# A change to a kernel

A Trainium2 kernel in raw Bass. Each change is traced through the code before it is run; then its result is given, and at the end why.

## The inputs

From the reference program:

~~~python
D_MODEL = 2048
BATCH = 1
SEQ = 256
DEPTH = 1
DEC_BATCH = 8
DEC_SEQ = 1
PAST_LEN = 2048
PAGE_SIZE = 128
N_MEM = 256
CHUNK = 128
GMLP_GROUPS = 6
GMLP_GROUP_DIM = 128
GMLP_WIDTH = GMLP_GROUPS * GMLP_GROUP_DIM
POOL_WINDOWS = (2, 4, 8, 16)
POOL_GROUPS = len(POOL_WINDOWS)
POOL_GROUP_DIM = 192
POOL_WIDTH = POOL_GROUPS * POOL_GROUP_DIM
POOL_STATE = max(POOL_WINDOWS) - 1
XA_HEADS = 4
XA_HEAD_DIM = 128
XA_WIDTH = XA_HEADS * XA_HEAD_DIM
N_BRANCHES = 3
IN_WIDTH = 2 * GMLP_WIDTH + POOL_WIDTH + XA_WIDTH + N_BRANCHES * D_MODEL
SPLITS = (GMLP_WIDTH, 2 * GMLP_WIDTH, 2 * GMLP_WIDTH + POOL_WIDTH,
          2 * GMLP_WIDTH + POOL_WIDTH + XA_WIDTH)
N_EXPERT_GROUPS = 4
EXPERTS_PER_GROUP = 8
N_EXPERTS = N_EXPERT_GROUPS * EXPERTS_PER_GROUP
TOP_K = 2
D_EXPERT = 512
EPS = 1e-6
kernel_name = "hybrid_gmlp_pool_memxattn_hmoe_step"
_drawn_inputs = setup_inputs
def setup_inputs(seed: int = 0) -> dict:
    key = jax.random.key(seed)
    ks = iter(jax.random.split(key, 48))
    f32 = jnp.float32
    def nrm(shape, scale):
        return jax.random.normal(next(ks), shape, f32) * scale
    def gain(shape):
        return 1.0 + 0.05 * jax.random.normal(next(ks), shape, f32)
    G, E = N_EXPERT_GROUPS, EXPERTS_PER_GROUP
    return {
        "x_prompt": nrm((BATCH, SEQ, D_MODEL), 1.0),
        "x_sample": nrm((DEC_BATCH, DEC_SEQ, D_MODEL), 1.0),
        "mem_prompt": nrm((BATCH, N_MEM, D_MODEL), 1.0),
        "cache_mem_k": nrm((DEPTH, DEC_BATCH, N_MEM, XA_HEADS, XA_HEAD_DIM), 1.0),
        "cache_mem_v": nrm((DEPTH, DEC_BATCH, N_MEM, XA_HEADS, XA_HEAD_DIM), 1.0),
        "state_pool": nrm((DEPTH, DEC_BATCH, POOL_STATE, POOL_WIDTH), 1.0),
        "g_mix": gain((DEPTH, D_MODEL)),
        "w_in": nrm((DEPTH, D_MODEL, IN_WIDTH), D_MODEL ** -0.5),
        "ln_v_g": gain((DEPTH, GMLP_WIDTH)),
        "ln_v_b": nrm((DEPTH, GMLP_WIDTH), 0.02),
        "w_s": nrm((DEPTH, GMLP_GROUPS, CHUNK, CHUNK), CHUNK ** -0.5),
        "b_s": gain((DEPTH, GMLP_GROUPS, CHUNK)),
        "w_pool": nrm((DEPTH, POOL_GROUPS, POOL_GROUP_DIM, POOL_GROUP_DIM), POOL_GROUP_DIM ** -0.5),
        "pool_scale": gain((DEPTH, POOL_WIDTH)),
        "g_mem": gain((DEPTH, D_MODEL)),
        "w_mkv": nrm((DEPTH, D_MODEL, 2 * XA_WIDTH), D_MODEL ** -0.5),
        "w_br_a": nrm((DEPTH, GMLP_WIDTH, D_MODEL), GMLP_WIDTH ** -0.5),
        "w_br_b": nrm((DEPTH, POOL_WIDTH, D_MODEL), POOL_WIDTH ** -0.5),
        "w_br_c": nrm((DEPTH, XA_WIDTH, D_MODEL), XA_WIDTH ** -0.5),
        "w_o": nrm((DEPTH, D_MODEL, D_MODEL), D_MODEL ** -0.5),
        "g_ffn": gain((DEPTH, D_MODEL)),
        "w_rg": nrm((DEPTH, D_MODEL, G), D_MODEL ** -0.5),
        "b_rg": nrm((DEPTH, G), 0.01),
        "w_re": nrm((DEPTH, G, D_MODEL, E), D_MODEL ** -0.5),
        "b_re": nrm((DEPTH, G, E), 0.01),
        "w_gate": nrm((DEPTH, G, E, D_MODEL, D_EXPERT), D_MODEL ** -0.5),
        "w_up": nrm((DEPTH, G, E, D_MODEL, D_EXPERT), D_MODEL ** -0.5),
        "w_down": nrm((DEPTH, G, E, D_EXPERT, D_MODEL), D_EXPERT ** -0.5),
        "g_final": gain((D_MODEL,)),
    }
def setup_inputs(seed=0):
    import zlib
    import numpy as np
    out = dict(_drawn_inputs(seed))
    spreads = {}
    factors = {'ln_v_b': 2.935, 'b_re': 8.39}
    for name, (base, spread) in spreads.items():
        noise = np.random.default_rng([zlib.crc32(name.encode()), seed]).standard_normal(out[name].shape)
        drawn = base * np.exp(spread * noise) if base else spread * noise
        out[name] = __import__('jax').numpy.asarray(drawn.astype(out[name].dtype))
    for name, factor in factors.items():
        out[name] = (out[name] * factor).astype(out[name].dtype)
    return out
~~~

## The kernel

This version passes the check below. Parts that the changes do not touch are left out, as marked.

~~~python
import concourse.bass as bass
from concourse import mybir
from contextlib import ExitStack
F32 = mybir.dt.float32
F32R = mybir.dt.float32r
I32 = mybir.dt.int32
ALU = mybir.AluOpType
ACT = mybir.ActivationFunctionType
AX = mybir.AxisListType
P = 128
D = 2048
KT = D // P
TP, TS = 256, 8
T = TP + TS
TILES = ((0, P), (P, P), (TP, TS))
# ... lines 16 to 18 left out
BW = GG * P
# ... lines 20 to 24 left out
NX = NG * NE
DE = 512
EPS = 1e-6
SCALE = float(DH) ** -0.5
CAP = 32
EPR = 4
ROUNDS = NX // EPR
CHUNK = 4096
CC = CHUNK // KT
# ... lines 34 to 38 left out
Z_COLS = (768, 1024, 1280, 2304, 2560, 1536, 1792, 2048, 0, 256, 512)
GATE_COL = 2816
# ... lines 41 to 51 stand in the diff
    _n += count
    return _n - count
# ... lines 54 to 72 left out
A_LT = _span(1)
A_POS = _span(1)
A_E = _n
AUX, TURN = 5, 4
# ... lines 77 to 83 stand in the diff
POOL_IN = ((0, 1), (0, 1, 2), (1, 2), (3, 4), (3, 4, 5), (4, 5))
N_PB = sum(len(ks) for ks in POOL_IN)
def branch_kernel(nc, io, outs):
    (x_prompt, x_sample, x_cols, mem_prompt, mem_cols, k_cols, cache_v, state_cols, gain_cols, dense_units, ln_v_g, ln_v_b,
     w_s_cols, b_s, pool_blocks, pool_scale, w_rg, b_rg, w_re, b_re, expert_chunks, g_final) = io
    (y_prompt, y_sample, new_k, new_v, new_st_p, new_st_s, new_gv) = outs
    ctx = ExitStack()
    with ctx:
        def sb(name, n, dt=F32):
            return ctx.enter_context(nc.sbuf_tensor(name, [P, n], dt))
        def sem(name):
            return ctx.enter_context(nc.semaphore(name))
        arena = -(-nc.sbuf_base // 32) * 32
        ring = sb("ring", 4 * CHUNK + P)
        x_all = sb("x_all", 3 * D)
        trunk = sb("trunk", 3 * KT * T)
        side = sb("side", 17424)
        ident = sb("ident", P)
        small = sb("small", 304)
        npass_i = sb("npass_i", 1, I32)
        bank = [ctx.enter_context(nc.psum_tensor(f"bank{i}", [P, 512], F32)) for i in range(8)]
        def view(t, at, *dims):
            n = 1
            for d in dims:
                n *= d
            v = t[:, at:at + n]
            if len(dims) == 1:
                return v
            names = "abc"[:len(dims)]
            pat = f"p ({' '.join(names)}) -> p {' '.join(names)}"
            return v.rearrange(pat, **dict(zip(names, dims)))
# ... lines 115 to 125 left out
        at = 0
        xs_rows, squares = view(side, 0, D), view(side, D, D)
# ... lines 128 to 132 left out
        gp = view(side, 2 * 3 * T, 4, T)
        hcol = view(side, 0, HRING, T)
# ... lines 135 to 141 stand in the diff
        diag = view(side, at + 1024, 5, P)
        Pp = [[view(side, at + b * 512 + t * NM, NM) for t in range(2)] for b in range(2)]
# ... lines 144 to 187 left out
        three = [mg_hi_f, mg_lo_f, split_part("xn_hi", TRUNK0, KT * T),
                 split_part("br_hi", SIDE0 + 4096, KT * T), split_part("br_lo", SIDE0 + 4096 + KT * T, KT * T),
                 split_part("xn_lo", CHUNK, KT * T)]
        mg_hi, mg_lo, xn_hi, br_hi, br_lo, xn_lo = [v.rearrange("p (j t) -> p j t", j=KT) for v in three]
        mem_hi = split_part("mem_hi", TRUNK0 + KT * T, KT * NM).rearrange("p (j t) -> p j t", j=KT)
        mem_lo = split_part("mem_lo", TRUNK0 + 2 * KT * T, KT * NM).rearrange("p (j t) -> p j t", j=KT)
# ... lines 194 to 205 stand in the diff
        at += 192
        far = view(side, at, 3, NX)
# ... lines 208 to 233 left out
        thr2 = view(side, at, 9)
# ... lines 235 to 241 stand in the diff
        at += 108
        pos = view(side, at, 3, NX + EPR)
# ... lines 244 to 246 left out
        assert at <= 4096 + 2 * KT * T
        at = 12544 + CHUNK
        wr = view(side, at, KT, 36)
# ... lines 250 to 262 stand in the diff
        gains, gmixc, gmemc, gffnr = view(small, 0, 48), view(small, 0, KT), view(small, 16, KT), view(small, 32, KT)
# ... lines 264 to 276 left out
        dg = view(small, 88, GG, TS)
        rc = view(small, 136, 4, 16)
# ... lines 279 to 285 stand in the diff
            sem("dg0_ready"), sem("xn_done"), sem("xn_hi_done"), sem("xn_ready"), sem("kt_ready"))
        gcol_in, const_in, ln_in, pool_in = sem("gcol_in"), sem("const_in"), sem("ln_in"), sem("pool_w_in")
        state_in, router_in, gfin_in = sem("state_in"), sem("router_in"), sem("gfin_in")
        cache_in = [sem(f"cache{i}_in") for i in range(6)]
        kv_out, gv_out, st_out, y_out = sem("kv_out"), sem("gv_out"), sem("st_out"), sem("y_out")
        z_ready, z_done = sem("z_ready"), sem("z_done")
        aux_ready, aux_done = sem("aux_ready"), sem("aux_done")
        br_ready, merged = sem("br_ready"), sem("merged")
        id_ok, pool_chain, rc_ok = sem("id_ok"), sem("pool_chain"), sem("rc_ok")
        act_chain, dve_chain = sem("act_chain"), sem("dve_chain")
        mem_sqrt, x_sqrt, ln_var, ln_sqrt = sem("mem_sqrt"), sem("x_sqrt"), sem("ln_var"), sem("ln_sqrt")
        ss_zero = sem("ss_zero")
        ln_done, negm_ready, exp_done = sem("ln_done"), sem("negm_ready"), sem("exp_done")
        ck_used, cv_used = sem("ck_used"), sem("cv_used")
        diff_ready, pad_ok = sem("diff_ready"), sem("pad_ok")
        s_ready, dg_ready = sem("s_ready"), sem("dg_ready")
        merge_step = sem("merge_step")
        sq_blk, h_var, h_sqrt, hsq_ready, rows_last, wr_ok, lt_ok, lgt_ready, hsq_done = (
            sem("sq_blk"), sem("h_var"), sem("h_sqrt"), sem("hsq_ready"), sem("rows_last"), sem("wr_ok"),
            sem("lt_ok"), sem("lgt_ready"), sem("hsq_done"))
        lg_ready, ht_ready, ht_done = sem("lg_ready"), sem("ht_ready"), sem("ht_done")
        pads_ok, qp_ready, u_used, ext_ready = sem("pads_ok"), sem("qp_ready"), sem("u_used"), sem("ext_ready")
        wsT_ok, zero_ok = sem("wsT_ok"), sem("zero_ok")
        raw_full = [sem("raw0_full"), sem("raw1_full")]
        hi_done, lo_done, br_split, br_hi_done = sem("hi_done"), sem("lo_done"), sem("br_split"), sem("br_hi_done")
        sp_step, xcol_in = sem("sp_step"), [sem("xcol0_in"), sem("xcol1_in")]
        lg_exp_in, lg_exp = sem("lg_exp_in"), sem("lg_exp")
        acc_ready, x_zero = sem("acc_ready"), sem("x_zero")
        tri_ok, sel_ready, np_ready = sem("tri_ok"), sem("sel_ready"), sem("np_ready")
# ... lines 315 to 321 stand in the diff
            return g * 64 + 16 * ((N_MKV + n) // 2 + 1)
# ... lines 323 to 329 stand in the diff
        def unit_load(sp, m, b):
# ... lines 331 to 333 left out
        def _(sp):
            def next_unit(m):
                if m >= 2:
                    sp.wait_ge(*lo_after(m - 2 - N_MKV))
                unit_load(sp, slice(m, m + 1), m % 2)
# ... lines 339 to 350 left out
            sp.dma_start(xs_rows[0:TS, :], x_sample[:, 0, :]).then_inc(x_in[1], 16)
# ... lines 352 to 359 left out
            for n in range(5 - N_MKV, N_Z + 2):
# ... lines 361 to 376 left out
                if n == 15:
                    values_load(2)
                    values_load(3)
                    sp.wait_ge(aux_ready, A_SS + 1)
# ... lines 381 to 386 left out
            with sp.Fori(0, N_GRP - 1) as g:
                for u in range(2, 10):
                    sp.wait_ge(*lo_after(N_Z + u - 2, g))
                    if u == 6:
                        sp.sem_inc(sp_step, 1)
# ... lines 392 to 405 stand in the diff
                    k = n - N_OUT
# ... lines 407 to 410 left out
                    if k >= 6 and k % 2 == 0:
# ... lines 412 to 417 stand in the diff
            sp.wait_ge(lg_ready, KT // 2 - 2)
            residual(KT - 2)
# ... lines 420 to 442 stand in the diff
                sp.wait_ge(y_final, i + 1)
                if i == 3:
                    sp.wait_ge(ya_final, 1)
                sp.dma_start(y_prompt[0, t * P:(t + 1) * P, cols], acc2[:, t, cols]).then_inc(y_out, 16)
            sp.wait_ge(y_final, 5)
            sp.wait_ge(ya_final, 2)
            sp.dma_start(y_sample[:, 0, :], acc(2, 0, D)).then_inc(y_out, 16)
            sp.wait_ge(y_out, 80)
        @block.gpsimd
        def _(pool):
            nc.gpsimd.memset(ident[:, :], 0.0).then_inc(pool_chain, 1)
            pool.wait_ge(pool_chain, 1)
# ... lines 455 to 460 stand in the diff
            row = lambda a, n: a.rearrange("(o n) -> o n", o=1).to_broadcast([n, a.shape[0]])
            pool.dma_start(wsT, w_s_cols).then_inc(const_in, 16)
            pool.dma_start(bs, b_s[0].rearrange("(o g) i -> o g i", o=1).to_broadcast([P, GG, P])).then_inc(const_in, 16)
            with nc.allow_non_contiguous_dma(reason="a few hundred words of per-channel constants"):
                pool.dma_start(pscale, pool_scale[0].rearrange("(k p) -> p k", p=P)).then_inc(const_in, 16)
                pool.dma_start(w00[0:TS, :], w_s_cols[0:1, :, 0].to_broadcast([TS, GG])).then_inc(const_in, 16)
# ... lines 467 to 483 left out
            pool.wait_ge(aux_ready, A_SO + 1)
            nc.gpsimd.memset(x[:, 2, :], 0.0).then_inc(x_zero, 1)
            pool.wait_ge(ln_done, 1)
            pool.dma_start(new_gv[0, :, 0, :], vN[0:TS, 2, :]).then_inc(gv_out, 16)
# ... lines 488 to 501 left out
            nc.gpsimd.tensor_tensor(wr, wr, gffnr.unsqueeze(2).to_broadcast([P, KT, 36]), ALU.mult).then_inc(wr_ok, 1)
            pool.wait_ge(br_ready, 2 * N_GRP)
# ... lines 504 to 509 stand in the diff
                           allow_small_or_imprecise_dtypes=True).then_inc(tri_ok, 1)
# ... lines 511 to 522 left out
            nc.gpsimd.memset(PwT, 0.0).then_inc(y_ready, 1)
# ... lines 524 to 527 left out
            pool.dma_start(x[S0:S0 + TS, 2, :], x[0:TS, 2, :]).then_inc(acc2_in, 16)
        @block.scalar
        def _(act):
            act.dma_start(gains, gain_cols).then_inc(gcol_in, 16)
            chain = [0]
            def link(ins):
                chain[0] += 1
                ins.then_inc(act_chain, 1)
                act.wait_ge(act_chain, chain[0])
# ... lines 537 to 539 left out
            def hi_piece(b, p):
                js = slice(p * KT // PIECES, (p + 1) * KT // PIECES)
                nc.scalar.activation(w_hi[b][:, js, :], raw[b][:, js, :], ACT.Copy).then_inc(hi_done, 1)
# ... lines 543 to 549 left out
            def mem_high(q):
                act.wait_ge(mem_in[q], 16)
                for j in range(4 * q, 4 * q + 4):
                    nc.scalar.activation(mem_hi[:, j, :], memT[:, j, :], ACT.Copy, scale=gmemc[:, j:j + 1]).then_inc(mem_hi_done, 1)
# ... lines 554 to 601 left out
            def exp_head(hd):
# ... lines 603 to 606 left out
                for t in range(2):
                    ins = nc.scalar.activation(Pp[hd % 2][t],
                                               ps[:, t * NM:(t + 1) * NM], ACT.Exp, bias=negm[:, hd, t:t + 1],
                                               scale=SCALE, accum_out=rs[:, hd, t:t + 1])
# ... lines 611 to 613 left out
            def exp_sample():
                act.wait_ge(negm_ready, 3)
                nc.scalar.activation(Ps, bank[2 + (A_SS + TURN) % AUX][:, 0:NM], ACT.Exp, bias=snegm,
                                     scale=SCALE, accum_out=srs).then_inc(exp_done, 1)
# ... lines 618 to 676 left out
            def branch_high(i):
                j0, j1 = BR_PARTS[i]
                nc.scalar.activation(br_hi[:, j0:j1, :], brT[:, j0:j1, :], ACT.Copy).then_inc(br_hi_done, 1)
# ... lines 680 to 699 left out
            nc.scalar.activation(lgT[64:64 + LG, :], bank[7][64:64 + LG, 0:T], ACT.Copy).then_inc(lgt_ready, 1)
            act.wait_ge(h_var, 1)
            nc.scalar.activation(rh, ssh, ACT.Sqrt, bias=eps_col).then_inc(h_sqrt, 1)
            act.wait_ge(aux_ready, A_O + KT)
            ps = bank[2 + (A_O + KT - 1 + TURN) % AUX]
            act.wait_ge(x_zero, 1)
            nc.scalar.activation(x[0:TS, 2, D - P:D], ps[0:TS, 2 * P:3 * P], ACT.Copy)
            nc.scalar.activation(x[:, 0:2, D - P:D], ps[:, 0:2 * P].rearrange("p (t c) -> p t c", t=2),
                                 ACT.Copy).then_inc(rows_last, 1)
# ... lines 709 to 713 left out
            for t in range(2):
                nc.scalar.activation(acc2[:, t, :], x[:, t, :], ACT.Copy).then_inc(acc_ready, 1)
            act.wait_ge(np_ready, 1)
            npass = act.value_load(npass_i[0:1, 0:1], min_val=1, max_val=9)
            with act.Fori(0, npass) as k:
                with act.Fori(0, ROUNDS) as r:
                    it = k * ROUNDS + r
                    act.wait_ge(e_used, it * CPR + (CREDIT + 8))
# ... lines 722 to 730 stand in the diff
                            if n == 3:
                                break
# ... lines 733 to 744 stand in the diff
                                     bias=ss_most[p0:p1, t:t + 1]).then_inc(f_sqrt, 1)
            act.wait_ge(f_rms, 2)
            nc.scalar.activation(acc2[:, 1, 1024:1536], acc2[:, 1, 1024:1536], ACT.Copy, scale=rx[:, 1:2]).then_inc(ya_final, 1)
            act.wait_ge(f_rms, 3)
            nc.scalar.activation(acc(2, 0, 1536), acc(2, 0, 1536), ACT.Copy, scale=rx[S0:S0 + TS, 2:3]).then_inc(ya_final, 1)
        @block.vector
        def _(dve):
            chain = [0]
            def link(ins):
                chain[0] += 1
                ins.then_inc(dve_chain, 1)
                dve.wait_ge(dve_chain, chain[0])
            def take(job):
                dve.wait_ge(aux_ready, job + 1)
# ... lines 759 to 763 left out
            V.memset(one_d, 1.0 / D).then_inc(pad_ok, 1)
            V.memset(eps_col, EPS).then_inc(ss_zero, 1)
            V.memset(small[:, 288:296], 1.0).then_inc(sq_done, 1)
            V.memset(rx, 1.0).then_inc(merged, 2)
            V.memset(rm, 1.0).then_inc(e_used, CREDIT)
# ... lines 769 to 779 left out
            def root_diag(root, i0, i1):
                link(V.reciprocal(r_all[:, i0:i1], r_all[:, i0:i1]))
                dve.wait_ge(id_ok, 1)
                for i in range(i0, i1):
                    V.tensor_scalar(diag[:, i, :], ident[:, :], r_all[:, i:i + 1], None, ALU.mult).then_inc(dg0_ready, 1)
# ... lines 785 to 1096 left out
            def slot_hot(e0, count):
                V.tensor_tensor(P01, pos[:, :, e0].unsqueeze(3).to_broadcast([P, 3, EPR, CAP]),
                                cidx.unsqueeze(1).unsqueeze(1).to_broadcast([P, 3, EPR, CAP]), ALU.is_equal).then_inc(p_step, 1)
                dve.wait_ge(p_step, count)
            def slot_weights(e0):
                V.tensor_tensor(Pw, P01, combx[:, :, e0].unsqueeze(3).to_broadcast([P, 3, EPR, CAP]), ALU.mult).then_inc(p_ready, 1)
# ... lines 1103 to 1110 left out
            def take_gather(q, base, job):
                dve.wait_ge(aux_ready, base + (A_E + job + 1))
                if q == 1:
                    V.tensor_copy(slot_rms, bank[7 - job % 2][:, 2 * P:2 * P + 1])
                V.tensor_tensor(xgT[:, 2 * q:2 * q + 2, :], bank[7 - job % 2][:, 0:2 * P].rearrange("p (j t) -> p j t", j=2),
                                gffnr[:, 2 * q:2 * q + 2].unsqueeze(2).to_broadcast([P, 2, P]), ALU.mult).then_inc(aux_done, 1)
# ... lines 1117 to 1126 left out
            for p1, t0, t1 in ((P, 0, 2), (TS, 2, 3)):
                n = t1 - t0
                hot = ohg[0:p1, t0:t1].unsqueeze(3).to_broadcast([p1, n, NG, NE])
                V.tensor_tensor(comb[0:p1, t0:t1], hot, esel[0:p1, t0:t1].unsqueeze(2).to_broadcast([p1, n, NG, NE]),
# ... lines 1131 to 1137 stand in the diff
            npass = dve.value_load(npass_i[0:1, 0:1], min_val=1, max_val=9)
            with dve.Fori(0, npass) as k:
                with dve.Fori(0, ROUNDS) as r:
                    it = k * ROUNDS + r
                    def add(n, job):
                        for t, (p0, p1, _, _) in enumerate(ACC):
                            dve.wait_ge(aux_ready, it * JPR + (A_E + job + t + 1))
                            xv = acc(t, n * 512, (n + 1) * 512)
                            V.tensor_tensor(xv, xv, bank[7 - (job + t) % 2][p0:p1, :], ALU.add).then_inc(aux_done, 1)
# ... lines 1147 to 1149 left out
                    dve.wait_ge(acc2_in, 16)
                    for t, (p0, p1, _, _) in enumerate(ACC):
                        dve.wait_ge(aux_ready, it * JPR + (A_E + JOB_LATE + t + 1))
                        V.tensor_copy(acc(t, 3 * 512, D), bank[2 + t][p0:p1, :]).then_inc(aux_done, 1)
                    dve.wait_ge(aux_ready, it * JPR + (A_E + JOB_PW + 1))
                    V.tensor_copy(PwT, bank[7 - JOB_PW % 2][:, 0:T]).then_inc(aux_done, 1)
                    slot_hot(bass.ds(r * EPR + EPR, EPR), k * (ROUNDS + 1) + (r + 2))
                    slot_weights(bass.ds(r * EPR + EPR, EPR))
                    dve.wait_ge(silu_done, it + 1)
                    dve.wait_ge(e_used, it * CPR + (CREDIT + 16))
                    V.scalar_tensor_tensor(out=h.rearrange("s j p -> s (j p)"), in0=bank[1][:, :], scalar=slot_rms, in1=hs,
                                           op0=ALU.mult, op1=ALU.mult).then_inc(h_ready, 1)
                    dve.wait_ge(aux_ready, it * JPR + (A_E + JOB_H + 1))
                    V.tensor_copy(hT.rearrange("p j s -> p (j s)"), bank[7 - JOB_H % 2][:, :]).then_inc(aux_done, 1)
                    take_gather(0, it * JPR, JOB_NEXT)
                    dve.wait_ge(sq_done, it * 9 + 1)
                    add(0, JOB_S[0])
                    add(1, JOB_S[1])
                    add(2, JOB_S[2])
                V.tensor_scalar(cidx, cidx, float(CAP), None, ALU.add).then_inc(p_step, 1)
                dve.wait_ge(p_step, k * (ROUNDS + 1) + (ROUNDS + 2))
# ... lines 1171 to 1179 stand in the diff
                V.reciprocal(rx[p0:p1, t:t + 1], rx[p0:p1, t:t + 1]).then_inc(f_rms, 1)
                dve.wait_ge(f_rms, t + 1)
            def scale(t, c0, c1):
                return V.tensor_scalar(acc(t, c0, c1), acc(t, c0, c1), rx[:, t:t + 1], None, ALU.mult)
# ... lines 1184 to 1190 stand in the diff
            scale_last(0).then_inc(y_final, 1)
            root(1)
            scale(1, 0, 1024).then_inc(y_final, 1)
# ... lines 1194 to 1197 left out
        def _(pe):
            mm, tr = nc.tensor.matmul, nc.tensor.transpose
# ... lines 1200 to 1219 left out
            def in_parts(signal, count):
                def rows(j):
                    if j % count == 0:
                        pe.wait_ge(signal, j // count + 1)
# ... lines 1224 to 1380 left out
            def out_rows(k):
# ... lines 1382 to 1385 left out
                ins.then_inc(aux_ready, 1)
# ... lines 1387 to 1392 left out
            def beside(k):
                def rows(j):
# ... lines 1395 to 1407 left out
            def stay_busy(n, b=1):
                for _ in range(n):
                    mm(bank[b][:, 0:P], ident[:, :], ident[:, :], start=True, stop=True)
# ... lines 1411 to 1414 left out
            for t in (2, 0, 1):
                t0, cnt = TILES[t]
# ... lines 1417 to 1419 left out
            ps = aux(A_LT)
            pe.wait_ge(lgt_ready, 2)
            pe.wait_ge(lt_ok, 2)
            for t, (t0, cnt) in enumerate(TILES):
                ins = mm(ps[0:cnt, t * LG:(t + 1) * LG], lgT[0:64 + LG, t0:t0 + cnt], fold[0:64 + LG, :], start=True, stop=True)
            ins.then_inc(aux_ready, 1)
            stay_busy(3)
            pe.wait_ge(rows_last, 1)
            for t in range(2):
# ... lines 1429 to 1435 stand in the diff
            mm(ps[:, 0:4 * NX], tri, sel4, start=True, stop=False)
            for u in range(3):
                ins = mm(ps[:, (u + 1) * NX:4 * NX].rearrange("p (t x) -> p t x", x=NX), ones,
                         self_[:, u, :].unsqueeze(1).to_broadcast([P, 3 - u, NX]), start=False, stop=u == 2)
            ins.then_inc(aux_ready, 1)
            stay_busy(4)
            def gather(q, base, job):
                pe.wait_ge(aux_done, base + (A_E + job - 1))
                ps = bank[7 - job % 2]
                for jj in range(2):
                    for t in range(3):
                        n = TILES[t][1]
                        ins = mm(ps[:, jj * P:(jj + 1) * P], hrow[0:n, t, 2 * q + jj, :], P01f[0:n, t, :],
                                 start=t == 0, stop=t == 2)
                if q == 1:
                    for t in range(3):
                        n = TILES[t][1]
                        ins = mm(ps[:, 2 * P:2 * P + 1], P01f[0:n, t, :], rh[0:n, t:t + 1], start=t == 0, stop=t == 2)
# ... lines 1454 to 1461 stand in the diff
            with pe.Fori(0, npass) as k:
                with pe.Fori(0, ROUNDS) as r:
                    it = k * ROUNDS + r
                    def eaux(q):
                        pe.wait_ge(aux_done, it * JPR + (A_E + q - 1))
                        return bank[7 - q % 2]
                    def scatter_late():
# ... lines 1469 to 1488 stand in the diff
                        if 1 <= c < 7:
                            gather(c + 1, it * JPR, c + 1)
                        if c == 7:
                            scatter_late()
                        if c == 8:
                            ps = eaux(JOB_PW)
                            pe.wait_ge(p_ready, it + 1)
                            for t, (t0, cnt) in enumerate(TILES):
                                ins = tr(ps[:, t0:t0 + cnt], Pwf[0:cnt, t, :], ident[0:cnt, 0:cnt])
                            ins.then_inc(aux_ready, 1)
                        if c == 0:
                            pe.wait_ge(aux_done, it * JPR + (A_E + JOB_NEXT + 1 - JPR))
                        elif c < 8:
                            pe.wait_ge(aux_done, it * JPR + (A_E + c + 1))
                        if c == 17:
                            pe.wait_ge(p_step, k * (ROUNDS + 1) + (r + 2))
                            gather(0, it * JPR, JOB_NEXT)
                        if c in (18, 20, 22):
                            scatter((c - 18) // 2)
                        if c == 19:
                            pe.wait_ge(aux_done, it * JPR + (A_E + JOB_LATE + 3))
# ... lines 1510 to 1515 stand in the diff
                            for j in range(4):
# ... lines 1517 to 1541 stand in the diff
_OUTS = [(1, 256, 2048), (8, 1, 2048), (128, 4, 256), (1, 1, 256, 4, 128), (128, 6, 15), (128, 768),
         (1, 8, 1, 768)]
def pack_experts(w_gate, w_up, w_down):
    import numpy as np
    out = np.empty((ROUNDS, CPR, P, CHUNK), np.float32)
    into = out.reshape(ROUNDS, CPR, P, 2, EPR, DE)
    for i, w in enumerate((w_gate, w_up)):
        w = np.asarray(w).reshape(ROUNDS, EPR, KT // 2, 2, P, DE)
# ... lines 1550 to 1557 left out
def pack_units(w_mkv, w_in, w_br_a, w_br_b, w_br_c, w_o):
# ... lines 1559 to 1566 left out
    for n in range(N_Z):
        c0 = Z_COLS[n // 2] + n % 2 * P
        put(N_MKV + n, win[:, c0:c0 + P])
    for g in range(N_GRP):
        for u in range(8):
            c0 = g * CC + u % 2 * P
# ... lines 1573 to 1586 left out
def pool_blocks(w_pool):
    import numpy as np
    full = np.zeros((BW, BW), np.float32)
# ... lines 1590 to 1598 left out
    arrays, ins, outs = {}, [], []
# ... lines 1600 to 1621 left out
~~~

## The check

Each version is built for the chip and then run in the instruction-level simulator with its race detector on. The run must end, and the outputs must be finite and agree with the reference within bounds. A version can fail by a data race, a semaphore race, a deadlock, NaN or inf, wrong values, a read of memory that it has not written, or a refusal by the build. The simulator fills memory that was never written with NaN and refuses most reads of bytes that still belong to an earlier tile.

## Change 1, to the kernel above

~~~diff
--- before.py
+++ after.py
@@ -41,11 +41,15 @@
 Z_V, Z_Q, Z_P, Z_U, Z_G = 8, 14, 18, 24, 30
 Z_O = Z_G + 6 * N_GRP
 Z_END = Z_O + 16
-ESLOTS = 8
 EORDER = (4, 5, 7, 6, 1, 0, 3, 2)
 EARLY = 5
 CPR = 24
-CREDIT = ESLOTS
+CREDIT = 8
+SLOT = [EORDER[c % 8] for c in range(CPR)]
+SLOT[14], SLOT[15], SLOT[22], SLOT[23] = 8, SLOT[6], SLOT[7], 8
+REFILL = ([(p, p + 8, 0) for p in range(6)] + [(6, 15, 0), (7, 22, 0)] + [(p, p + 8, 0) for p in range(8, 14)] +
+          [(14, 23, 0), (15, 6, 1)] + [(p, p - 16, 1) for p in range(16, 22)] + [(22, 7, 1), (23, 14, 1)])
+SP_STEPS = (0, 6, 7, 8, 14, 15, 16, 22, 23)
 _n = 0
 def _span(count):
     global _n
@@ -77,7 +81,7 @@
 JPR = 22
 BR_PARTS = ((12, 16), (0, 6), (6, 12))
 JOB_LATE, JOB_PW, JOB_H, JOB_NEXT, JOB_S = 8, 11, 12, 13, (14, 17, 20)
-S0 = 32
+S0, G0 = 32, 64
 ACC = ((0, P, 0, P), (0, P, P, P), (S0, S0 + TS, TP - S0, S0 + TS))
 HRING = 4
 LG = 36
@@ -135,7 +139,7 @@
         h_squares = view(side, 4 * T, T)
         lgT = view(side, 5 * T, T)
         fold = view(side, 6 * T, LG)
-        sq_rows = view(side, 7 * T, 3, P)
+        sq_rows = view(side, 6 * T + LG, 3, P)
         at = 4096
         vC = view(side, at, NH, NM)
         kvV = view(side, at + 1024, 2, 512)
@@ -194,12 +198,15 @@
         e_slot = {0: view(ring, 0, CHUNK), 1: view(ring, CHUNK, CHUNK), 2: view(ring, UNIT0 + CHUNK, CHUNK),
                   3: view(ring, UNIT0, CHUNK), 4: view(side, 4096, CHUNK), 5: view(side, 8192, CHUNK),
                   6: view(trunk, 0, CHUNK), 7: view(side, 12544, CHUNK)}
-        y = view(side, 0, 4, 512)
-        hs = view(side, 2048, 512)
-        h = view(side, 2560, 4, P)
+        nine_halves = [view(trunk, CHUNK + 2 * D, CHUNK // 2), view(side, 0, CHUNK // 2)]
+        def weights(s, jj):
+            half = nine_halves[jj] if s == 8 else e_slot[s][:, jj * (CHUNK // 2):(jj + 1) * (CHUNK // 2)]
+            return half.rearrange("p (e n) -> p e n", e=EPR)
+        y = view(side, 2048, 2, 512)
+        hs, h = view(side, 2048, 512), view(side, 2048, 4, P)
         hT = view(side, 3072, 4, P)
-        PwT = view(side, 3584, T)
-        at = 7 * T
+        PwT = view(side, 3784, T)
+        at = 2048
         beats = view(side, at, 192).rearrange("p (t i j) -> p t i j", t=3, i=NE)
         at += 192
         duel = view(side, at, 192).rearrange("p (t i j) -> p t i j", t=3, i=NE)
@@ -235,7 +242,7 @@
         at += 9
         npf = view(side, at, 2)
         at += 2
-        assert at <= 3584, at
+        assert at <= 3784, at
         at = 12288
         combx = view(side, at, 3, NX + EPR)
         comb = combx[:, :, 0:NX].rearrange("p t (g e) -> p t g e", g=NG)
@@ -250,13 +257,18 @@
         lgb = view(side, at + 576, 36)
         Pw = side[:, at:at + 384].rearrange("p (t e c) -> p t e c", t=3, e=EPR)
         Pwf = view(side, at, 3, P)
-        at += 384
+        at += 616
+        shift = view(side, at, S0 + TS)
+        at += S0 + TS
+        ones_g = view(side, at, P)
+        at += P
         assert at <= 17424, at
         acc2 = view(trunk, CHUNK, 2, D)
-        gfin = view(trunk, CHUNK + 2 * D, D)
         xgT = view(trunk, CHUNK + 3 * D, KT, P)
         P01 = trunk[:, CHUNK + 3 * D + KT * P:].rearrange("p (t e c) -> p t e c", t=3, e=EPR)
         P01f = view(trunk, CHUNK + 3 * D + KT * P, 3, P)
+        g_row, ones_row = x_all[G0:G0 + 1, 2 * D:3 * D], ones_g[G0:G0 + 1, :]
+        g_last = view(trunk, CHUNK + 3 * D + 4 * P, 512)
         hrow = x_all.rearrange("p (t j c) -> p t j c", t=3, j=KT)
         def acc(t, c0, c1):
             return acc2[:, t, c0:c1] if t < 2 else x[S0:S0 + TS, 2, c0:c1]
@@ -279,7 +291,7 @@
         wsum = view(small, 200, TS)
         tmp16 = view(small, 208, 16)
         smx, snegm, srs = view(small, 224, 1), view(small, 225, 1), view(small, 226, 1)
-        full = [sem(f"slot{i}_full") for i in range(8)]
+        full = [sem(f"slot{i}_full") for i in range(9)]
         mem_in, x_in, xt_in = [sem(f"mem{i}_in") for i in range(4)], [sem("x0_in"), sem("x1_in")], sem("xt_in")
         unit0_in, mrow_in, mem_hi_done, mem_ready, ones_ok = sem("unit0_in"), sem("mrow_in"), sem("mem_hi_done"), sem("mem_ready"), sem("ones_ok")
         dg0_ready, xn_done, xn_hi_done, xn_ready, kt_ready = (
@@ -315,7 +327,8 @@
         e_used, p_ready, p_step, silu_done, h_ready, y_ready = (
             sem("e_used"), sem("p_ready"), sem("p_step"), sem("silu_done"), sem("h_ready"), sem("y_ready"))
         sq_done, f_var, f_sqrt, f_rms = sem("sq_done"), sem("f_var"), sem("f_sqrt"), sem("f_rms")
-        half_full, acc2_in = sem("half_full"), sem("acc2_in")
+        half_full, acc2_in, shift_ok, ones_g_ok = sem("half_full"), sem("acc2_in"), sem("shift_ok"), sem("ones_g_ok")
+        gf_ready, gf2_ready, gf3_ready = sem("gf_ready"), sem("gf2_ready"), sem("gf3_ready")
         y_final, ya_final, fin_ready, fin_sq, y_zero = (
             sem("y_final"), sem("ya_final"), sem("fin_ready"), sem("fin_sq"), sem("y_zero"))
         def raw_count(n, g=0):
@@ -323,7 +336,9 @@
         def lo_after(n, g=0):
             return lo_done, g * (8 * PIECES) + PIECES * (N_MKV + n + 1)
         def expert_full(c):
-            return sum(16 for k in range(c % ESLOTS, c + 1, ESLOTS))
+            return sum(32 if k == 14 else 16 for k in range(c + 1) if SLOT[k] == SLOT[c])
+        def slot_fills(c):
+            return expert_full(max(k for k in range(CPR) if SLOT[k] == SLOT[c]))
         units_v = dense_units.rearrange("m p n -> p m n")
         chunk_v = expert_chunks.rearrange("r c p n -> p c r n")
         raw = [view(ring, b * KT * P, KT, P) for b in range(2)]
@@ -392,14 +407,17 @@
                     unit_load(sp, bass.ds(g * 8 + (N_MKV + N_Z + u), 1), u % 2)
             def residual(k):
                 sp.dma_start(hcol[:, k % HRING:k % HRING + 2, :], x_cols[:, k:k + 2, :]).then_inc(xcol_in[k // 2 % 2], 16)
+            def half_load(c, jj, round_of):
+                sp.dma_start(nine_halves[jj].rearrange("p (o n) -> p o n", o=1),
+                             chunk_v[:, c, round_of, jj * (CHUNK // 2):(jj + 1) * (CHUNK // 2)]).then_inc(
+                                 half_full if c == CPR - 1 and jj else full[8], 16)
             def expert_load(c, round_of):
-                s = EORDER[c % ESLOTS]
-                if c < CPR - 1:
+                s = SLOT[c]
+                if s == 8:
+                    half_load(c, 0, round_of)
+                    half_load(c, 1, round_of)
+                else:
                     sp.dma_start(e_slot[s].rearrange("p (o n) -> p o n", o=1), chunk_v[:, c, round_of, :]).then_inc(full[s], 16)
-                else:
-                    for part, signal in ((slice(0, CHUNK // 2), full[s]), (slice(CHUNK // 2, CHUNK), half_full)):
-                        sp.dma_start(e_slot[s][:, part].rearrange("p (o n) -> p o n", o=1),
-                                     chunk_v[:, c, round_of, part]).then_inc(signal, 16)
             for n in range(N_OUT - 6, N_OUT + 16):
                 next_unit(N_MKV + n)
                 if n >= N_OUT:
@@ -412,6 +430,9 @@
                         sp.wait_ge(aux_ready, A_O + k - 4)
                         sp.wait_ge(lg_ready, k // 2 - 2)
                         residual(k - 2)
+                    if k == 2:
+                        sp.wait_ge(x_zero, 1)
+                        sp.dma_start(g_row, g_final.rearrange("(o n) -> o n", o=1)).then_inc(gfin_in, 16)
                     if 3 <= k < 3 + 2 * EARLY and k % 2:
                         expert_load(k // 2 - 1, slice(0, 1))
             sp.wait_ge(aux_ready, A_O + KT - 4)
@@ -420,23 +441,27 @@
             for c, (signal, count) in enumerate((lo_after(N_OUT + 15), (z_ready, Z_END - 1), (z_ready, Z_END))):
                 sp.wait_ge(signal, count)
                 expert_load(EARLY + c, slice(0, 1))
-            sp.dma_start(gfin, g_final.rearrange("(o n) -> o n", o=1).to_broadcast([P, D])).then_inc(gfin_in, 16)
+            half_load(14, 0, slice(0, 1))
+            sp.wait_ge(aux_ready, A_LT + 1)
+            half_load(14, 1, slice(0, 1))
             sp.wait_ge(np_ready, 1)
             npass = sp.value_load(npass_i[0:1, 0:1], min_val=1, max_val=9)
             with sp.Fori(0, npass) as k:
                 with sp.Fori(2, ROUNDS + 1) as r:
-                    for c in range(ESLOTS, CPR + ESLOTS):
-                        sp.wait_ge(e_used, k * (ROUNDS * CPR) + r * CPR + (c + 1 - 2 * CPR))
-                        if c in (8, 16):
+                    for p, c, later in REFILL:
+                        sp.wait_ge(e_used, k * (ROUNDS * CPR) + r * CPR + (p + 1 + CREDIT - 2 * CPR))
+                        if p in SP_STEPS:
                             sp.sem_inc(sp_step, 1)
-                        expert_load(c % CPR, bass.ds(r + (c // CPR - 2), 1))
-                for c in range(ESLOTS, CPR):
-                    sp.wait_ge(e_used, k * (ROUNDS * CPR) + ((ROUNDS - 1) * CPR + c + 1))
-                    expert_load(c, slice(ROUNDS - 1, ROUNDS))
+                        expert_load(c, bass.ds(r + (later - 2), 1))
+                for p, c, later in REFILL:
+                    if not later:
+                        sp.wait_ge(e_used, k * (ROUNDS * CPR) + ((ROUNDS - 1) * CPR + p + 1 + CREDIT))
+                        expert_load(c, slice(ROUNDS - 1, ROUNDS))
                 with sp.If(k < npass - 1):
-                    for c in range(ESLOTS):
-                        sp.wait_ge(e_used, k * (ROUNDS * CPR) + (ROUNDS * CPR + c + 1))
-                        expert_load(c, slice(0, 1))
+                    for p, c, later in REFILL:
+                        if later:
+                            sp.wait_ge(e_used, k * (ROUNDS * CPR) + ((ROUNDS - 1) * CPR + p + 1 + CREDIT))
+                            expert_load(c, slice(0, 1))
                 sp.nop()
             for i in range(4):
                 t, cols = i // 2, slice(i % 2 * 1024, (i % 2 + 1) * 1024)
@@ -455,6 +480,7 @@
             nc.gpsimd.affine_select(out=ident[:, :], in_=ident[:, :], compare_op=ALU.not_equal, fill=1.0, base=0,
                                     pattern=[[-1, P]], channel_multiplier=1).then_inc(id_ok, 1)
             nc.gpsimd.memset(ones_0, 1.0).then_inc(ones_ok, 1)
+            nc.gpsimd.memset(ones_g, 1.0).then_inc(ones_g_ok, 1)
             pool.wait_ge(z_ready, N_MKV)
             nc.gpsimd.memset(ppad_flat, 0.0).then_inc(zero_ok, 1)
             nc.gpsimd.memset(qpad_flat, 0.0).then_inc(zero_ok, 1)
@@ -504,6 +530,8 @@
             pool.wait_ge(merged, 2 + 2 * N_GRP)
             nc.gpsimd.memset(lgT, 0.0).then_inc(lt_ok, 1)
             nc.gpsimd.tensor_tensor(fold, ident[:, 0:LG], ident[:, 64:64 + LG], ALU.add).then_inc(lt_ok, 1)
+            nc.gpsimd.memset(shift[0:TS, 0:S0], 0.0).then_inc(shift_ok, 1)
+            nc.gpsimd.tensor_copy(shift[0:TS, S0:S0 + TS], ident[0:TS, 0:TS]).then_inc(shift_ok, 1)
             nc.gpsimd.memset(comb, 0.0).then_inc(tri_ok, 1)
             nc.gpsimd.memset(sel4, 0.0).then_inc(tri_ok, 1)
             nc.gpsimd.iota(cut2, pattern=[[1, NE]], base=2 - (NE - 1), channel_multiplier=0,
@@ -722,9 +750,9 @@
                     nc.scalar.activation(hs, bank[0][:, :], ACT.Silu, scale=slot_rms).then_inc(silu_done, 1)
                     for n in range(4):
                         act.wait_ge(e_used, it * CPR + (CREDIT + 18 + 2 * n))
-                        if n == 3:
-                            act.wait_ge(sq_done, it * 9 + 10)
-                        nc.scalar.activation(y[:, n, :], bank[2 + n][:, :], ACT.Copy).then_inc(y_ready, 1)
+                        if n:
+                            act.wait_ge(sq_done, it * 9 + (3 * n + 1))
+                        nc.scalar.activation(y[:, n % 2, :], bank[2 + n][:, :], ACT.Copy).then_inc(y_ready, 1)
                         if n == 0:
                             nc.scalar.activation(ssf[:, 2:3], eps_col, ACT.Sqrt)
                         for t, (p0, p1, _, _) in enumerate(ACC):
@@ -733,12 +761,12 @@
                             q = 3 * n + t
                             act.wait_ge(aux_done, it * JPR + (A_E + JOB_S[n] + t + 1))
                             act.wait_ge(sq_done, it * 9 + (q + 1))
-                            nc.scalar.activation(y[p0:p1, 3, :], acc(t, n * 512, (n + 1) * 512), ACT.Square,
+                            nc.scalar.activation(y[p0:p1, 1 - n % 2, :], acc(t, n * 512, (n + 1) * 512), ACT.Square,
                                                  scale=D ** -0.5, accum_out=ssh4[p0:p1, t, n:n + 1]).then_inc(sq_done, 1)
             act.wait_ge(f_var, 1)
             for t, (p0, p1, _, _) in enumerate(ACC):
                 act.wait_ge(fin_ready, t + 1)
-                nc.scalar.activation(y[p0:p1, t, :], bank[2 + t][p0:p1, :], ACT.Square, scale=D ** -0.5,
+                nc.scalar.activation(y[p0:p1, 0, :], bank[2 + t][p0:p1, :], ACT.Square, scale=D ** -0.5,
                                      accum_out=ssf[p0:p1, t:t + 1]).then_inc(fin_sq, 1)
                 act.wait_ge(fin_sq, t + 1)
                 nc.scalar.activation(rx[p0:p1, t:t + 1], ssf[p0:p1, t:t + 1], ACT.Sqrt,
@@ -1131,7 +1159,7 @@
                                 ALU.mult).then_inc(sel_ready, 1)
             dve.wait_ge(sel_ready, 4)
             slot_weights(slice(0, EPR))
-            V.memset(y[:, 3, :], 0.0).then_inc(y_zero, 1)
+            V.memset(y[:, 1, :], 0.0).then_inc(y_zero, 1)
             link(V.tensor_scalar(pos[:, :, NX:NX + EPR], pos[:, :, 0:EPR], -float(CAP), None, ALU.add))
             link(V.tensor_copy(combx[:, :, NX:NX + EPR], combx[:, :, 0:EPR]))
             dve.wait_ge(np_ready, 1)
@@ -1171,9 +1199,13 @@
             dve.wait_ge(sq_done, npass * (9 * ROUNDS) + 1)
             link(V.tensor_reduce(ss_most, ssh4[:, :, 0:3], AX.X, ALU.add))
             V.tensor_scalar(ss_most, ss_most, EPS, None, ALU.add).then_inc(f_var, 1)
-            dve.wait_ge(gfin_in, 16)
-            for t, (p0, p1, _, _) in enumerate(ACC):
-                link(V.tensor_tensor(acc(t, 0, 1536), acc(t, 0, 1536), gfin[p0:p1, 0:1536], ALU.mult))
+            for q, signal in ((0, gf_ready), (1, gf_ready), (6, gf2_ready)):
+                dve.wait_ge(signal, npass * ROUNDS)
+                c0 = 512 * min(q, 2)
+                for t, (p0, p1, _, _) in enumerate(ACC):
+                    ins = V.tensor_tensor(acc(t, c0, c0 + 512), acc(t, c0, c0 + 512), bank[q][p0:p1, :], ALU.mult)
+            dve.wait_ge(gf3_ready, npass * ROUNDS)
+            link(V.tensor_copy(g_last, bank[7][:, :]))
             def root(t):
                 p0, p1, _, _ = ACC[t]
                 dve.wait_ge(f_sqrt, t + 1)
@@ -1184,7 +1216,7 @@
             def scale_last(t):
                 p0, p1, _, _ = ACC[t]
                 return V.scalar_tensor_tensor(out=acc(t, 1536, D), in0=bank[2 + t][p0:p1, :], scalar=rx[p0:p1, t:t + 1],
-                                              in1=gfin[p0:p1, 1536:D], op0=ALU.mult, op1=ALU.mult)
+                                              in1=g_last[p0:p1, :], op0=ALU.mult, op1=ALU.mult)
             root(0)
             scale(0, 0, 1024).then_inc(y_final, 1)
             scale(0, 1024, 1536)
@@ -1429,7 +1461,9 @@
                 if t == 0:
                     pe.wait_ge(aux_done, A_O + KT - 1)
                 mm(bank[2 + t][:, :], ident[:, :], x[:, t, 3 * 512:D], start=True, stop=False)
-            stay_busy(5)
+            pe.wait_ge(shift_ok, 2)
+            mm(bank[4][0:S0 + TS, :], shift[0:TS, :], x[0:TS, 2, 3 * 512:D], start=True, stop=False)
+            stay_busy(3)
             pe.wait_ge(sel_ready, 2)
             pe.wait_ge(tri_ok, 9)
             ps = aux(A_POS)
@@ -1454,8 +1488,8 @@
                 ins.then_inc(aux_ready, 1)
             pe.wait_ge(p_step, 1)
             gather(0, 0, 0)
-            pe.wait_ge(acc2_in, 16)
-            mm(bank[4][0:S0 + TS, :], ident[:, 0:S0 + TS], x[:, 2, 3 * 512:D], start=True, stop=False)
+            pe.wait_ge(ones_g_ok, 1)
+            pe.wait_ge(gfin_in, 16)
             pe.wait_ge(np_ready, 1)
             npass = pe.value_load(npass_i[0:1, 0:1], min_val=1, max_val=9)
             pe.wait_ge(aux_done, A_E + 1)
@@ -1469,20 +1503,21 @@
                         pe.wait_ge(y_ready, it * 4 + 1)
                         pe.wait_ge(y_zero, 1)
                         for t, (_, _, t0, cnt) in enumerate(ACC):
-                            mm(bank[2 + t][0:cnt, :], PwT[:, t0:t0 + cnt], y[:, 3, :], start=False,
+                            mm(bank[2 + t][0:cnt, :], PwT[:, t0:t0 + cnt], y[:, 1, :], start=False,
                                stop=True).then_inc(aux_ready, 1)
                     def last_columns(t):
                         cnt = ACC[t][3]
-                        rows = acc2[:, t, 3 * 512:D] if t < 2 else x[:, 2, 3 * 512:D]
-                        mm(bank[2 + t][0:cnt, :], ident[:, 0:cnt], rows, start=True, stop=False)
+                        rows, n = (acc2[:, t, 3 * 512:D], P) if t < 2 else (x[0:S0 + TS, 2, 3 * 512:D], S0 + TS)
+                        mm(bank[2 + t][0:cnt, :], ident[0:n, 0:cnt], rows, start=True, stop=False)
+                    def final_gain(q, b):
+                        return mm(bank[b][:, :], ones_row, g_row[:, q * 512:(q + 1) * 512], start=True, stop=True)
                     def scatter(n):
                         for t, (_, _, t0, cnt) in enumerate(ACC):
                             ps = eaux(JOB_S[n] + t)
                             if t == 0:
                                 pe.wait_ge(y_ready, it * 4 + (n + 2))
-                            mm(ps[0:cnt, :], PwT[:, t0:t0 + cnt], y[:, n, :], start=True, stop=True).then_inc(aux_ready, 1)
+                            mm(ps[0:cnt, :], PwT[:, t0:t0 + cnt], y[:, n % 2, :], start=True, stop=True).then_inc(aux_ready, 1)
                     for c in range(CPR):
-                        s = EORDER[c % ESLOTS]
                         if c == 1:
                             pe.wait_ge(aux_done, it * JPR + (A_E + 1))
                             gather(1, it * JPR, 1)
@@ -1510,6 +1545,13 @@
                             last_columns(0)
                         if c == 21:
                             last_columns(1)
+                        if c == 18:
+                            final_gain(0, 0)
+                        if c == 20:
+                            final_gain(1, 1).then_inc(gf_ready, 1)
+                        if c == CPR - 1:
+                            pe.wait_ge(aux_done, it * JPR + (A_E + JOB_S[2] + 2))
+                            final_gain(2, 6).then_inc(gf2_ready, 1)
                         if c == 16:
                             ps = eaux(JOB_H)
                             pe.wait_ge(h_ready, it + 1)
@@ -1517,25 +1559,27 @@
                                 ins = tr(ps[:, j * P:(j + 1) * P], h[:, j, :], ident[:, :])
                             ins.then_inc(aux_ready, 1)
                             pe.wait_ge(aux_done, it * JPR + (A_E + JOB_H + 1))
-                        pe.wait_ge(full[s], it * expert_full(CPR - ESLOTS + c % ESLOTS) + expert_full(c))
-                        w = e_slot[s].rearrange("p (j e n) -> p j e n", e=EPR, j=2)
+                        pe.wait_ge(full[SLOT[c]], it * slot_fills(c) + expert_full(c))
                         for jj in range(2):
+                            w = weights(SLOT[c], jj)
                             if jj and c == CPR - 1:
                                 last_columns(2)
+                                pe.wait_ge(aux_done, it * JPR + (A_E + JOB_S[2] + 3))
+                                final_gain(3, 7).then_inc(gf3_ready, 1)
                                 pe.wait_ge(half_full, it * 16 + 16)
                             for e in range(EPR):
                                 sl = slice(e * CAP, (e + 1) * CAP)
                                 if c < 16:
                                     j = 2 * (c % 8) + jj
-                                    ins = mm(bank[c // 8][sl, :], xgT[:, j, sl], w[:, jj, e, :], start=j == 0, stop=j == KT - 1)
+                                    ins = mm(bank[c // 8][sl, :], xgT[:, j, sl], w[:, e, :], start=j == 0, stop=j == KT - 1)
                                 else:
                                     n, j = (c - 16) // 2, 2 * (c % 2) + jj
-                                    ins = mm(bank[2 + n][sl, :], hT[:, j, sl], w[:, jj, e, :],
+                                    ins = mm(bank[2 + n][sl, :], hT[:, j, sl], w[:, e, :],
                                              start=j == 0, stop=j == 3)
                         ins.then_inc(e_used, 1)
             pe.wait_ge(y_ready, npass * (4 * ROUNDS) + 1)
             for t, (_, _, t0, cnt) in enumerate(ACC):
-                mm(bank[2 + t][0:cnt, :], PwT[:, t0:t0 + cnt], y[:, 3, :], start=False, stop=True).then_inc(fin_ready, 1)
+                mm(bank[2 + t][0:cnt, :], PwT[:, t0:t0 + cnt], y[:, 1, :], start=False, stop=True).then_inc(fin_ready, 1)
 _INS = ["x_prompt", "x_sample", "x_cols", "mem_prompt", "mem_cols", "k_cols", "cache_mem_v", "state_cols", "gain_cols",
         "dense_units", "ln_v_g", "ln_v_b", "w_s_cols", "b_s", "pool_blocks", "pool_scale", "w_rg", "b_rg", "w_re", "b_re",
         "expert_chunks", "g_final"]
~~~

### Trace

1. Hunks in order.
   - Constants: `ESLOTS` becomes `CREDIT = 8`, with `SLOT`, `REFILL` and `SP_STEPS`. New `G0 = 64`.
   - `side`: `sq_rows` to 6T+36, `y` halved to [2,512] at 2048, `hs`/`h` both at 2048, `PwT` to 3784, routing scratch from 2048, new `shift` and `ones_g`.
   - `trunk`: `gfin` becomes half of a ninth slot; `g_last` lies in `xgT`. `g_row` is partition 64 of `x_all` tile 2.
   - Semaphores: nine `full`, plus `shift_ok`, `ones_g_ok`, `gf_ready`, `gf2_ready`, `gf3_ready`.
   - SP: `half_load`, `g_row` load, refill loops. Pool: two constants. ACT: `y` ping-pong. DVE: gain from banks 0, 1, 6, 7. PE: `shift` matmul into bank 4, `final_gain`, new slot waits.

2. Slots. `SLOT` is 4,5,7,6,1,0,3,2 | 4,5,7,6,1,0,8,3 | 4,5,7,6,1,0,2,8. Slot 3 holds chunks 6, 15; slot 2 holds 7, 22; slot 8 holds 14, 23. `REFILL` pairs (6,15), (7,22), (14,23), (15,6), (22,7), (23,14), and each pair shares a slot. All 24 targets occur once, in rising p.

3. Fill counts. Slot 8: chunk 14 adds 32 to `full[8]`; chunk 23 adds 16 there and 16 to `half_full`. `expert_full(14)=32`, `expert_full(23)=48`, `slot_fills=48`. PE waits it*48+32, then it*48+48. Can chunk 23's half fill chunk 14's count? It is issued only once `e_used` shows chunk 14 consumed, so no. Slots 2 and 3 give 16 and 32 per 32; the other six give 16, 32, 48.

4. Refill waits. r=2, p=0: 24+1+8-48 = -15 is wrong on its face; recomputed, r*CPR is 48, so 48+0+1+8-48 = 9, which is credit 8 plus chunk 0. r=2, p=23: 32, chunk 23 of round 0, then chunk 14 of round 1 loads. r=8, p=23: 176, loading round 7. The tail waits 168+p+9: p=14 gives 191, then chunk 23 loads. Under `If`, p=23 gives 200 = 8+192. No chunk waits on its own consumer, so no cycle.

5. Bytes of the ninth slot. Half 0 is trunk 8192..10240, exactly the old `gfin`, loaded after the same `Z_END` wait; `xgT` starts at 10240. Half 1 is side 0..2048, over `hcol` (0..1056), `h_squares` (to 1320), `lgT` (to 1584), `fold` (to 1620), `sq_rows` (1620..2004). SP waits `aux_ready, A_LT + 1`, signalled by the matmuls that read `lgT` and `fold`. The last accesses to `sq_rows` stand in left-out lines, so their order against that wait is not decidable here.

6. Space. `shift`: 16640+616 = 17256, past `lgb` (17216..17252), to 17296; `ones_g` to 17424, equal to the assert. `PwT` 3784..4048 stays below slot 4 at 4096. Scratch starts 200 later and its limit rises by 200. `ones_g` is set at the very start; whether an earlier tile uses the side's last 128 words is in left-out views.

7. `y` ping-pong.
   - `hs`/`h` share y[0]. ACT writes `hs` after chunk 7, while y[0] was last read by the prior round's `scatter(2)` at c=22: PE order closes it. `h` over `hs` is the same element in and out.
   - n=0: copy to y[0] after `e_used` chunk 17, past the transposes of `h` at c=16. Squares go to y[1], whose late read was at c=7.
   - n=1: ACT waits `sq_done` it*9+4, which is 1+3 squares. Squares into y[0] wait for the DVE add of `scatter(1)`, which PE ran after `scatter(0)`.
   - n=2 waits 7; squares into y[1] follow `scatter(2)`, so `scatter(1)` has finished. n=3 waits 10 and leaves the copy in y[1], which `scatter_late` and the final matmuls read. `sq_done` starts at 1, so all three constants fit.
   - The final squares all use y[0], while PE reads y[1].

8. First round: DVE clears y[:,1] at 2560..3072, now inside the routing scratch. DVE took the A_POS result before `pos` existed, which retires the PE reads of that job's operands. Its own earlier reads are covered by its wait for `sel_ready` 4. Any other reader is in left-out lines.

9. `g_row`. Pool clears `x[:,2,:]`, signals `x_zero`, and SP waits for it before the DMA. The old bank 4 matmul contracted all 128 partitions; would it now take in the gain row? `shift[0:TS]` has K=8, and `last_columns(2)` reads `x[0:S0+TS]`, so partition 64 stays out. `gather` reads 8 rows. `ones_row` and `g_row` both start at partition 64, K=1, a legal row position.

10. `shift`: 8×40, zeros then identity, gives rows 32..39 = x rows 0..7 and zeros above. Its operands wait on `shift_ok` 2, `rows_last` and `aux_done`. Bank 4 is now written before `aux(A_POS)`. Does A_LT or A_POS occupy bank 4? Banks 2 and 3 are already held there, so the two consecutive jobs lie in 4,5 or in 5,6. The spans before A_LT are left out, so this cannot be computed; 5,6 is safe, 4,5 is not.

11. PE dropped `acc2_in`. `last_columns(2)` reads x[32:40] at c=23; at c=19 PE waited `JOB_LATE + 3`, whose DVE copies follow `acc2_in`. Closed.

12. Gain banks. Bank 0 at c=18 and bank 1 at c=20: `h_ready`, awaited at c=16, follows Silu and the bank 1 read. Jobs 20, 21, 22 use banks 7, 6, 7. Bank 6 waits `A_E+22`, so job 21 is consumed; bank 7 waits `A_E+23`, so job 22 is. DVE adds do not depend on chunk 23, so there is no hang. Later rounds overwrite in PE order; after the last round none of these banks is rewritten.

13. DVE tail. The nine products wait for npass*8 on `gf_ready` (one increment per round, though two matmuls) and `gf2_ready`. `link` on the `g_last` copy follows them on a strict FIFO, so scaling and ACT's `ya_final` see finished data. `sq_done` guards ACT's earlier reads of `acc`. `g_last` (10752..11264) covers xgT j=4..7, last read at c=11; `take_gather(0)` writes only j=0,1. `scale_last` has one PSUM input.

14. Weighing: every printed protocol closes. The riskiest new access is the bank 4 matmul ahead of A_POS, then half 1 over `sq_rows` and the early `ones_g`. Printed lines show no fault in them: `aux_ready, A_LT + 1` covers the PE readers, and the wait on `rows_last` covers the bank's ACT reader. The forecast is a pass, with doubt kept for those hidden neighbours.

Verdict before the run: it passes the check (chance of passing: 68 in 100).

### Result

The version failed with a data race.

~~~text
PsumBankConflict: PSUM bank conflict (core 0): PE WRITE(bank6) and the earlier PE WRITE(bank6) both use PSUM bank 6, partitions 0-31, and nothing orders them: the earlier instruction is PE instruction #5828 and engine PE is only synchronized with PE instructions through #5819. PSUM collision: two Tensor Engine matmuls from different row tiles (stationary operands at SBUF partitions 64 and 0, tiling mode 32x128) write the same PSUM bank quadrant (partitions 0-127 and 0-127) without ordering. The PE array runs different row tiles of one tiling mode concurrently; on trn2 this is NRT error 1004 (PSUM_COLLISION) at 4 or more fp32 columns per matmul and silently wrong sums at 1-2 columns.
Prior Instruction I-6703 :  PE Matmult wait:S[aux_done]>=R[PE_tmp_6700] out=[dt.float32@bank6_set:[[512, 128], [1, 512]]] in=[dt.float32@x_all_set+398336:[[6144, 1], [1, 512]], dt.float32@side_set+1132432:[[17424, 1], [1, 128]]] start_tensor_calc=True stop_tensor_calc=True tile_size=(32, 128) tile_position=(64, 0)  update:S[gf2_ready]++1
Current Instruction I-6329 :  PE Matmult out=[dt.float32@bank6_set:[[512, 128], [1, 128]]] in=[dt.float32@trunk_set+12544:[[12672, 8], [1, 128]], dt.float32@x_all_set+4352:[[6144, 8], [1, 128]]] start_tensor_calc=False stop_tensor_calc=True tile_size=(32, 128) tile_position=(0, 0) 
~~~

## Trying a fix

The earlier write is `final_gain(2, 6)`: its operands `ones_row` and `g_row` start at `G0` = 64, with K=1, so tile (64, 0) of mode 32x128. The current write is the t=2 matmul of `gather(1, ...)` in the next round: job 1 takes bank 7-1=6, and `P01f[0:n]` and `hrow[0:n]` have n=8 from partition 0. The gather waits on `aux_done`, which no DVE instruction raises after that gain matmul, so PE is synchronized only through #5819. Queue order does not separate row tiles. `final_gain(3, 7)` has the same slip against `gather(2, ...)`, job 2, bank 7. The change that put the gain row at partition 64 set it off. A repair can make PE await completion of both gain matmuls. `gf2_ready` and `gf3_ready` already signal it, and c == 0 precedes every reuse in the next round.

~~~diff
--- before.py
+++ after.py
@@ -1534,4 +1534,6 @@
                         if c == 0:
                             pe.wait_ge(aux_done, it * JPR + (A_E + JOB_NEXT + 1 - JPR))
+                            pe.wait_ge(gf2_ready, it)
+                            pe.wait_ge(gf3_ready, it)
                         elif c < 8:
                             pe.wait_ge(aux_done, it * JPR + (A_E + c + 1))
~~~

Each signal rises once per round, so at the start of round `it` both counts are `it`; round 0 waits for zero. The increments come from earlier PE instructions, so no cycle arises, and later increments follow the waits. Banks 0 and 1 are reused only by K=128 matmuls, another mode, and chunk 0 had already written bank 0 without complaint. The remaining risk is a fault in later rounds or in the DVE tail that the stop hid. Chance of passing: 83 in 100.

The patched version passed the check.

The run confirms that both waits together pass; the version was not run on a chip, and no run tested either wait alone. They cure the fault. "which no DVE instruction raises after that gain matmul" is too strong: job 22's add may raise `aux_done` later, but does not wait for it. "reused only by K=128 matmuls" omits `final_gain` itself, same row tile. By the printed lines the two waits could also stand at c == 1, before `gather(1, ...)`; no run tried that.

## Why change 1 failed

The deciding rule stands in the message and on the Trainium skill's PSUM page: different row tiles may not access one bank together, and software must order them. The earlier kernel had the K=8 gather but no printed matmul at row 64.

The chip is unclear: full-height matmuls stand between the pair, and the TensorE page says matmuls start and complete in program order, while the PSUM page demands synchronization.

The trace in hindsight. The first forecast, a pass, was wrong. Step 9 saw "K=1, a legal row position" and stopped at legality of the operand. It had also just noted "`gather` reads 8 rows", the other half of the pair. Step 12 then closed reuse with "Later rounds overwrite in PE order", assuming that queue order suffices between any two TensorE writes. Step 14's "every printed protocol closes" rests on that assumption and is false. The bank 7 pair is a second instance by the printed lines; no run reported it, and the patched version waits for both gain matmuls.

Step 10's doubt over bank 4 and step 5's over `sq_rows` name no fault found here; the patched version keeps both layouts and passed. The slot and refill counts in steps 2 to 4 hold on recount.

To carry over. When a change adds a TensorE write whose operands span only part of the array's rows, at whatever start partition, list every other such write to the same PSUM bank and quadrants, the next loop round included. Where two of them use different row tiles of one tiling mode, require that the later one is ordered after the completion of the earlier one by a semaphore wait or an explicit drain, not by queue order alone.
